# Transformer layer: three attention branches, gated mixing, FFN, gated final addition

A Trainium2 kernel in Tile, and a series of changes to it. Each change is traced through the code, then its result is given.

The kernel runs one layer for 256 tokens of width 2048: input projections, the fox, nsa and dsa attention branches, a gated mix, two layer norms, a feed-forward block of width 5632 and a gated final addition. `gemm` streams weights by DMA from the sync queue into `raw`, splits them into F32R `hi` and `lo` tiles with ScalarE and VectorE, and accumulates three products per k-tile in PSUM banks from `acc`. The attention pieces are Python generators in `side`; `tick()` runs after each `gemm` round and lets up to three of them issue their next instructions, which use PSUM banks from `scp`. On-chip data sits in pools with fixed slot counts, a slot being taken at a tile's first write and freed after its last reader. The framework places the waits between writers and readers of each tile.

## The inputs

The reference program's inputs, by name, type and shape:

~~~text
x: float32 [1, 256, 2048]
p: float32 [1, 1, 256, 256]
w_in: float32 [1, 2048, 11874]
fox_f_bias: float32 [1, 6]
nsa_pe_k: float32 [1, 32, 128]
nsa_pe_v: float32 [1, 32, 128]
nsa_cmp_k1: float32 [1, 4096, 256]
nsa_cmp_k2: float32 [1, 256, 128]
nsa_cmp_v1: float32 [1, 4096, 256]
nsa_cmp_v2: float32 [1, 256, 128]
dsa_kv_norm: float32 [1, 256]
dsa_kv_up: float32 [1, 256, 256]
w_br_fox: float32 [1, 768, 2048]
w_br_nsa: float32 [1, 512, 2048]
w_br_dsa: float32 [1, 768, 2048]
w_out: float32 [1, 2048, 2048]
ln1_g: float32 [1, 2048]
ln1_b: float32 [1, 2048]
w_ffn_in: float32 [1, 2048, 11264]
w_ffn_out: float32 [1, 5632, 2048]
ln2_g: float32 [1, 2048]
ln2_b: float32 [1, 2048]
w_ple_in: float32 [1, 256, 2048]
w_ple_gate: float32 [1, 2048, 2048]
~~~

## The kernel

This version passes the check below.

~~~python
import math
from contextlib import ExitStack
import numpy as np
import concourse.bass as bass
import concourse.tile as tile
from concourse import mybir
from concourse._compat import with_exitstack
F32 = mybir.dt.float32
F32R = mybir.dt.float32r
AF = mybir.ActivationFunctionType
ALU = mybir.AluOpType
P = 128
S = 256
DM = 2048
KT = DM // P
DFF = 5632
HD = 128
SCALE = HD ** -0.5
ALPHA = 2.0 ** 0.25
NEG = -1e30
BIG = 3e38
WIDTH, TICKS, YS, YC = 3, 3, 2, 2
LONG1, LONG2, LONG3 = 8, 7, 5
WARM = 9
NCMP = 15
PSUM = bass.MemoryType.PSUM
_W = [
    ("fox_q", 768), ("fox_k", 768), ("fox_v", 768), ("fox_f", 6),
    ("nsa_q", 512), ("nsa_kc", 128), ("nsa_vc", 128), ("nsa_ks", 128), ("nsa_vs", 128),
    ("nsa_kw", 128), ("nsa_vw", 128), ("nsa_g", 12),
    ("dsa_q", 768), ("dsa_ckv", 256), ("idx_q", 1024), ("idx_k", 64), ("idx_w", 16),
    ("gate", 6144),
]
_OFF, _o = {}, 0
for _n, _w in _W:
    _OFF[_n] = (_o, _w)
    _o += _w
def _cols(name, a=0, b=None):
    o, w = _OFF[name]
    return (o + a, o + (w if b is None else b))
CHUNKS = {
    "c1": [_cols("dsa_ckv"), _cols("nsa_kc"), _cols("idx_k"), _cols("idx_w"), _cols("fox_f"), _cols("nsa_g")],
    "c2": [_cols("idx_q", 0, 512)],
    "c3": [_cols("idx_q", 512, 1024)],
    "c4": [_cols("dsa_q", 0, 512)],
    "c5": [_cols("dsa_q", 512, 768), _cols("nsa_ks"), _cols("nsa_kw")],
    "c6": [_cols("nsa_q", 0, 384), _cols("nsa_vc")],
    "c7": [_cols("nsa_q", 384, 512), _cols("nsa_vs"), _cols("nsa_vw")],
}
for _h in range(6):
    CHUNKS[f"f{_h}"] = [_cols(n, _h * HD, (_h + 1) * HD) for n in ("fox_q", "fox_k", "fox_v")]
CONST = {}
def _const_array():
    parts, at = [], 0
    def add(name, a):
        nonlocal at
        full = np.zeros((P, a.shape[1]), np.float32)
        full[: a.shape[0]] = a
        CONST[name] = (at, a.shape[1])
        at += a.shape[1]
        parts.append(full)
    i = np.arange(P)
    causal = np.where(i[None, :] <= i[:, None], 0.0, NEG).astype(np.float32)
    def tables(dim):
        inv = np.float32(1.0) / (np.float32(10000.0) ** (np.arange(0, dim, 2, dtype=np.float32) / np.float32(dim)))
        ang = np.arange(S, dtype=np.float32)[:, None] * inv[None, :].astype(np.float32)
        return np.cos(ang).astype(np.float32), np.sin(ang).astype(np.float32)
    c, s = tables(HD)
    ci, si = tables(64)
    add("ident", np.eye(P, dtype=np.float32))
    for h in range(2):
        add(f"icos{h}", np.concatenate([ci[h * P:(h + 1) * P]] * 2, 1))
        add(f"isin{h}", si[h * P:(h + 1) * P])
    add("tri", (i[:, None] <= i[None, :]).astype(np.float32))
    CONST["first"] = (0, at)
    for h in range(2):
        add(f"cos{h}", np.concatenate([c[h * P:(h + 1) * P]] * 2, 1))
        add(f"sin{h}", s[h * P:(h + 1) * P])
    CONST["second"] = (0, at)
    add("mask", np.concatenate([causal, np.zeros((P, P), np.float32), causal], 1))
    ends = np.arange(NCMP) * 16 + 31
    add("cosc", np.concatenate([c[ends]] * 2, 1))
    add("sinc", s[ends])
    ok = (ends[None, :] <= np.arange(S)[:, None]).astype(np.float32)
    for h in range(2):
        add(f"cmask{h}", np.where(ok[h * P:(h + 1) * P] > 0, 0.0, NEG).astype(np.float32))
    for h in range(2):
        add(f"cok{h}", ok[h * P:(h + 1) * P])
    add("two", np.concatenate([np.eye(NCMP, dtype=np.float32)] * 2, 0))
    return np.concatenate(parts, 1)
_CONSTS = _const_array()
@with_exitstack
def build(ctx: ExitStack, tc: tile.TileContext, A: dict):
    nc = tc.nc
    PE, DVE, ACT, POOL = nc.tensor, nc.vector, nc.scalar, nc.gpsimd
    keep = ctx.enter_context(tc.tile_pool(name="keep", bufs=1))
    wp = ctx.enter_context(tc.tile_pool(name="wp", bufs=4))
    k4 = ctx.enter_context(tc.tile_pool(name="k4", bufs=16))
    gp = ctx.enter_context(tc.tile_pool(name="gp", bufs=3))
    acc = ctx.enter_context(tc.tile_pool(name="acc", bufs=4, space=PSUM))
    scp = ctx.enter_context(tc.tile_pool(name="scp", bufs=4, space=PSUM))
    ident = keep.tile([P, P], F32, name="ident")
    def acc_tile():
        return acc.tile([P, 512], F32, name="acc")
    def sc_tile():
        return scp.tile([P, 512], F32, name="sc")
    def halves(src, hi, lo):
        ACT.activation(hi, src, AF.Copy)
        DVE.tensor_sub(lo, src, hi.bitcast(F32))
    def weight_group(src, nk, w, pool=None):
        raw = wp.tile([P, 1024], F32, name="raw", bufs=3)
        if pool is None:
            hi = wp.tile([P, 1024], F32R, name="whi")
            lo = wp.tile([P, 1024], F32R, name="wlo")
        else:
            hi, lo = (pool.tile([P, 1024], F32R, name=f"w{x}4", tag="k4") for x in "hl")
        n = nk * w
        nc.sync.dma_start(raw[:, :n].rearrange("p (k w) -> p k w", k=nk), src)
        halves(raw[:, :n], hi[:, :n], lo[:, :n])
        v = lambda t: t[:, :n].rearrange("p (k w) -> p k w", k=nk)
        return v(hi), v(lo)
    side, now, newest = [], [0], [None]
    def add(gen, *after):
        task = {"gen": gen, "after": after, "done": False, "at": 0}
        side.append(task)
        return task
    def tick():
        now[0] += 1
        active = [t for t in side if all(u["done"] for u in t["after"])][:WIDTH]
        for t in [t for t in active if t["at"] <= now[0]][:TICKS]:
            try:
                t["at"] = now[0] + (next(t["gen"]) or 1)
            except StopIteration:
                t["done"] = True
                side.remove(t)
    def gemm(src, X, kt, w, sizes=(), spare=(), between=None, parts=1):
        ps = [acc_tile() for _ in range(1 + parts)]
        cols = [[(ps[0][:, :w], slice(0, w))], []]
        for i in range(parts):
            cols[1].append((ps[1 + i][:, :w // parts], slice(i * w // parts, (i + 1) * w // parts)))
        nk = 1
        while nk * 2 * w <= 1024 and nk < 8:
            nk *= 2
        rest, at = list(sizes), 0
        while at < kt:
            W = []
            sizes = rest.pop(0) if rest else [nk]
            many = len(sizes) > 4
            for g, n in enumerate(sizes):
                n = min(n, kt - at)
                pool = spare[g] if many and g < len(spare) else None
                hi, lo = weight_group(src[:, at:at + n, :], n, w, pool)
                W.append((at, n, hi, lo))
                at += n
            newest[0] = lo
            for half in range(2):
                if half and not rest and at == kt and between:
                    between(ps)
                c = slice(half * P, (half + 1) * P)
                for o, d in cols[half]:
                    for k0, n, hi, lo in W:
                        for k in range(k0, k0 + n):
                            xh, xl = X(k)
                            h, l = hi[:, k - k0, d], lo[:, k - k0, d]
                            PE.matmul(o, xh[:, c], h, start=(k == 0), stop=False)
                            PE.matmul(o, xl[:, c], h, start=False, stop=False)
                            PE.matmul(o, xh[:, c], l, start=False, stop=(k == kt - 1))
            tick()
        return ps
    class Halves:
        def __init__(self, *pools):
            self.t = []
            for pool in pools:
                self.add(pool)
        def add(self, pool):
            self.t.append(tuple(pool.tile([P, 4, S], F32R, name=f"k4{x}", tag="k4") for x in "hl"))
        def __call__(self, k):
            h, l = self.t[k // 4]
            return h[:, k % 4, :], l[:, k % 4, :]
        def put(self, k, n, half, src, hi_from=None):
            h, l = self.t[k // 4]
            c = slice(half * P, (half + 1) * P)
            halves(src, h[:, k % 4:k % 4 + n, c], l[:, k % 4:k % 4 + n, c])
    def to_dmajor(X, k0, src, half):
        tp = sc_tile()
        for i in range(4):
            PE.transpose(tp[:, i * P:(i + 1) * P], src[:, i * P:(i + 1) * P], ident)
        X.put(k0, 4, half, tp.rearrange("p (n t) -> p n t", n=4))
    def g_tile():
        return gp.tile([P, 2, 512], F32, name="g", tag="g")
    def gates(n):
        G = {}
        for b, name in enumerate(("fox", "nsa", "dsa")):
            ps = gemm(A["gate"][b * 4 + n], X, KT, 512)
            G[name] = g_tile()
            for h in range(2):
                ACT.activation(G[name][:, h, :], ps[h], AF.Sigmoid)
        return G
    with ExitStack() as at:
        ka = at.enter_context(tc.tile_pool(name="ka", bufs=7))
        cp = at.enter_context(tc.tile_pool(name="cp", bufs=1))
        tm = at.enter_context(tc.tile_pool(name="tm", bufs=2))
        sm = at.enter_context(tc.tile_pool(name="sm", bufs=4))
        ones = cp.tile([P, P], F32, name="ones")
        DVE.memset(ones, 1.0)
        pw = sc_tile()
        for _ in range(WARM):
            PE.matmul(pw[:, :P], ones, ones, start=True, stop=True)
        X = Halves(*[k4] * 4)
        x_at = [0]
        def load_x(k):
            while x_at[0] <= k:
                k0 = x_at[0]
                n = 1 if k0 < 2 else 2
                raw = tm.tile([P, 2, S], F32, name="ra", bufs=4)
                nc.sync.dma_start(raw[:, :n], A["xT"][:, k0:k0 + n, :])
                h, l = X.t[k0 // 4]
                b = slice(k0 % 4, k0 % 4 + n)
                halves(raw[:, :n], h[:, b, :], l[:, b, :])
                x_at[0] = k0 + n
        def X_first(k):
            load_x(k)
            return X(k)
        cst = cp.tile([P, _CONSTS.shape[1]], F32, name="cst")
        C = {n: cst[:, a:a + w] for n, (a, w) in CONST.items()}
        gkv = cp.tile([P, 256], F32, name="gkv")
        fbias = cp.tile([P, 6], F32, name="fbias")
        peT = cp.tile([P, 2, 32], F32, name="peT")
        kvup = cp.tile([P, 2, 256], F32, name="kvup")
        cmp2 = cp.tile([P, 2, 2, P], F32, name="cmp2")
        half_c = cp.tile([P, 2], F32, name="half_c")
        n1, n2 = CONST["first"][1], CONST["second"][1]
        def load(tile, src, part=None):
            t = tile if part is None else tile[:, part]
            corner = t
            while len(corner.shape) > 2:
                corner = corner[:, 0]
            POOL.tensor_copy(corner[:1, :1], newest[0].bitcast(F32)[:1, 0, :1])
            nc.sync.dma_start(t, src if part is None else src[:, part])
        def load_first():
            load(cst, A["consts"], slice(0, n1))
            load(gkv, A["dsa_kv_norm"].partition_broadcast(P))
            load(fbias, A["fox_f_bias"].partition_broadcast(P))
            DVE.tensor_copy(ident, C["ident"])
            POOL.memset(half_c, -0.5)
        def load_rest():
            load(kvup, A["kvup"])
            yield
            load(cst, A["consts"], slice(n1, n2))
            yield 3
            load(cst, A["consts"], slice(n2, cst.shape[1]))
            yield 3
            load(peT, A["peT"])
            load(cmp2, A["cmp2"])
        def bc_heads(t, nh):
            return t.unsqueeze(1).broadcast_to([t.shape[0], nh, t.shape[1]])
        def rope(src, nh, d, cos, sin, out):
            n = src.shape[0]
            h = d // 2
            tb = tm.tile([P, 512], F32, name="rb", bufs=1)
            s3 = src.rearrange("p (n d) -> p n d", n=nh)
            o3 = out.rearrange("p (n d) -> p n d", n=nh)
            b3 = tb[:n, :nh * d].rearrange("p (n d) -> p n d", n=nh)
            DVE.tensor_tensor(o3, s3, bc_heads(cos, nh), op=ALU.mult)
            DVE.tensor_tensor(b3[:, :, :h], s3[:, :, h:], bc_heads(sin, nh), op=ALU.mult)
            DVE.tensor_tensor(b3[:, :, h:], s3[:, :, :h], bc_heads(sin, nh), op=ALU.mult)
            DVE.tensor_sub(o3[:, :, :h], o3[:, :, :h], b3[:, :, :h])
            DVE.tensor_add(o3[:, :, h:], o3[:, :, h:], b3[:, :, h:])
        def transposed(src, dst, copy=None):
            n = src.shape[1] // P
            tp = sc_tile()
            for i in range(n):
                PE.transpose(tp[:, i * P:(i + 1) * P], src[:, i * P:(i + 1) * P], ident)
            (copy or ACT.copy)(dst, tp[:, :n * P].rearrange("p (n t) -> p n t", n=n))
        def softmax(qT, kT, mask, gate, out):
            ps = sc_tile()
            PE.matmul(ps[:, 0:P], qT[:, 0:P], kT[:, 0:P], start=True, stop=True)
            PE.matmul(ps[:, P:384], qT[:, P:S], kT, start=True, stop=True)
            p = tm.tile([P, 384], F32, name="p", bufs=3)
            nm = sm.tile([P, 2], F32, name="nm")
            rs = sm.tile([P, 2], F32, name="rs")
            for h, c in enumerate((slice(0, P), slice(P, 384))):
                DVE.tensor_tensor_reduce(p[:, c], ps[:, c], mask[:, c], scale=-SCALE, scalar=BIG,
                                         op0=ALU.add, op1=ALU.min, accum_out=nm[:, h:h + 1])
                ACT.activation(p[:, c], p[:, c], AF.Exp, bias=nm[:, h:h + 1], scale=-1.0,
                               accum_out=rs[:, h:h + 1])
            rr = sm.tile([P, 2], F32, name="rr")
            DVE.reciprocal(rr, rs)
            if gate is not None:
                DVE.tensor_mul(rr, rr, gate)
            for h, c in enumerate((slice(0, P), slice(P, 384))):
                DVE.tensor_scalar(p[:, c], p[:, c], rr[:, h:h + 1], None, op0=ALU.mult)
            yield YS
            tp = sc_tile()
            for i in range(3):
                PE.transpose(tp[:, i * P:(i + 1) * P], p[:, i * P:(i + 1) * P], ident)
            ACT.copy(out, tp[:, :384])
        def probs():
            return tm.tile([P, 384], F32, name="pT", bufs=4)
        def values(po, v, pT, start, stop):
            PE.matmul(po[:, 0:S], v(0), pT[:, 0:S], start=start, stop=False)
            PE.matmul(po[:, P:S], v(1), pT[:, S:384], start=False, stop=stop)
        def put_o(hl, po):
            halves(po[:, :S], *hl)
        def chunk(name, **kw):
            w = sum(b - a for a, b in CHUNKS[name])
            return gemm(A["att_" + name], kw.pop("x", X), KT, w, **kw)
        hs = [slice(0, P), slice(P, S)]
        nsT = ka.tile([P, 4, S], F32, name="nsT", tag="ka")
        dkT = ka.tile([P, 4, S], F32, name="dkT", tag="ka")
        vt = ka.tile([P, 2, 512], F32, name="vt", tag="ka")
        ssq = cp.tile([P, 2], F32, name="ssq")
        rms = cp.tile([P, 2], F32, name="rms")
        zs = cp.tile([P, 2, 98], F32, name="zs")
        g_nsa = cp.tile([P, 12, 2], F32, name="g_nsa")
        cum = cp.tile([P, 2, 6], F32, name="cum")
        lf = cp.tile([P, 4, 2, 6], F32, name="lf")
        sel = cp.tile([P, 384], F32, name="sel")
        work = cp.tile([P, 384], F32, name="work")
        cmpv = cp.tile([NCMP, P], F32, name="cmpv")
        cmpk = cp.tile([P, NCMP], F32, name="cmpk")
        pc8 = cp.tile([P, 8, NCMP], F32, name="pc8")
        mx = cp.tile([P, 3, 8], F32, name="mx")
        O = Halves(*[k4] * 4)
        blk = [None, None]
        R = {}
        def ra():
            return tm.tile([P, 512], F32, name="ra", bufs=4)
        def rc():
            return tm.tile([P, P], F32, name="rc")
        def after_c1(ps):
            for h in range(2):
                ACT.copy(zs[:, h, :], ps[h][:, 384:482])
            junk = ra()
            for h in range(2):
                ACT.activation(junk[:, :256], ps[h][:, :256], AF.Square, accum_out=ssq[:, h:h + 1])
            DVE.tensor_scalar(rms, ssq, 1.0 / 256.0, 1e-6, op0=ALU.mult, op1=ALU.add)
            POOL.tensor_tensor(rms, rms, half_c, op=ALU.pow)
            ts = []
            for h in range(2):
                t = ra()
                ACT.copy(t[:, 256:384], ps[h][:, 256:384])
                rope(zs[:, h, :64], 1, 64, C[f"icos{h}"], C[f"isin{h}"], t[:, 384:448])
                POOL.tensor_copy(t[:, 448:512], t[:, 384:448])
                DVE.scalar_tensor_tensor(t[:, :256], ps[h][:, :256], rms[:, h:h + 1], gkv, op0=ALU.mult, op1=ALU.mult)
                ts.append(t)
            yield YC
            nT = ka.tile([P, 4, S], F32, name="nT", tag="ka")
            for h in range(2):
                tp = sc_tile()
                for i in range(4):
                    PE.transpose(tp[:, i * P:(i + 1) * P], ts[h][:, i * P:(i + 1) * P], ident)
                tv = tp.rearrange("p (n t) -> p n t", n=4)
                ACT.copy(nT[:, 0:2, hs[h]], tv[:, 0:2, :])
                DVE.tensor_copy(nsT[:, 2, hs[h]], tv[:, 2, :])
                DVE.tensor_copy(dkT[:, 3, hs[h]], tv[:, 3, :])
                yield
            DVE.tensor_scalar(zs[:, :, 64:80], zs[:, :, 64:80], 1.0 / 32.0, None, op0=ALU.mult)
            for h in range(2):
                pk = sc_tile()
                for k in range(2):
                    PE.matmul(pk[:, :256], nT[:, k, hs[h]], kvup[:, k, :], start=(k == 0), stop=(k == 1))
                t = rc()
                rope(pk[:, :P], 1, P, C[f"cos{h}"], C[f"sin{h}"], t[:, :P])
                ACT.copy(vt[:, h, 256:384], pk[:, P:256])
                yield
                transposed(t[:, :P], dkT[:, 2:3, hs[h]])
            ACT.activation(g_nsa, zs[:, :, 86:98].rearrange("p h g -> p g h"), AF.Exp, scale=-1.0)
            DVE.tensor_scalar(g_nsa, g_nsa, 1.0, None, op0=ALU.add)
            DVE.reciprocal(g_nsa, g_nsa)
            for h in range(2):
                DVE.tensor_add(lf[:, 0, h, :], zs[:, h, 80:86], fbias)
            ACT.activation(lf[:, 1], lf[:, 0], AF.Abs)
            ACT.activation(lf[:, 2], lf[:, 1], AF.Exp, scale=-1.0)
            ACT.activation(lf[:, 2], lf[:, 2], AF.Ln, bias=1.0)
            DVE.scalar_tensor_tensor(lf[:, 3], lf[:, 0], 0.0, lf[:, 2], op0=ALU.min, op1=ALU.subtract)
            yield
            pc = sc_tile()
            PE.matmul(pc[:, 0:6], C["tri"], lf[:, 3, 0, :], start=True, stop=True)
            PE.matmul(pc[:, 6:12], ones, lf[:, 3, 0, :], start=True, stop=False)
            PE.matmul(pc[:, 6:12], C["tri"], lf[:, 3, 1, :], start=False, stop=True)
            DVE.tensor_scalar(cum, pc[:, :12].rearrange("p (h n) -> p h n", h=2), math.sqrt(HD), None, op0=ALU.mult)
        def values_c(ps):
            t = ra()
            for h in range(2):
                ACT.copy(t[:, hs[h]], ps[h][:, 384:512])
            yield
            tp = sc_tile()
            for h in range(2):
                PE.transpose(tp[:, hs[h]], t[:, hs[h]], ident)
            ACT.copy(nsT[:, 3, :], tp[:, :S])
        def blocks(j):
            raw = nsT[:, 2 + j, :]
            win = bass.AP(tensor=raw.tensor, offset=raw.offset, ap=[list(raw.ap[0]), [1, 32], [16, NCMP]])
            a = ra()[:, :32 * NCMP].rearrange("p (l c) -> p l c", l=32)
            DVE.tensor_tensor(a, win, peT[:, j, :].unsqueeze(2).broadcast_to([P, 32, NCMP]), op=ALU.add)
            b = ka.tile([P, 32, 2 * NCMP], F32R, name=f"blk{j}", tag="ka")
            halves(a, b[:, :, :NCMP], b[:, :, NCMP:])
            blk[j] = b
        def queries(ps, nh, d, dst):
            w = nh * d
            pre = "i" if d == 64 else ""
            ts = []
            for h in range(2):
                t = ra()
                rope(ps[h][:, :w], nh, d, C[f"{pre}cos{h}"], C[f"{pre}sin{h}"], t[:, :w])
                ts.append(t)
            yield
            for h in range(2):
                transposed(ts[h][:, :w], dst(h))
                yield
        def key_queries(ps):
            ts = []
            for h in range(2):
                t = ra()
                rope(ps[h], 4, P, C[f"cos{h}"], C[f"sin{h}"], t)
                ts.append(t)
            yield
            for h in range(2):
                tp = sc_tile()
                for i in range(4):
                    PE.transpose(tp[:, i * P:(i + 1) * P], ts[h][:, i * P:(i + 1) * P], ident)
                tv = tp.rearrange("p (n t) -> p n t", n=4)
                ACT.copy(dkT[:, 0:2, hs[h]], tv[:, 0:2, :])
                DVE.tensor_copy(nsT[:, 0:2, hs[h]], tv[:, 2:4, :])
                yield
        def index_scores(i, q):
            if i == 0:
                POOL.tensor_copy(work, C["mask"])
            for j in range(4):
                ts = []
                for e in range(2):
                    r = slice(e * 64, (e + 1) * 64)
                    pi = sc_tile()
                    PE.matmul(pi[:, 0:P], q[r, j, 0:P], dkT[r, 3, 0:P], start=True, stop=True)
                    PE.matmul(pi[:, P:384], q[r, j, P:S], dkT[r, 3, :], start=True, stop=True)
                    t = tm.tile([P, 384], F32, name="ri")
                    ACT.activation(t[:, :384], pi[:, :384], AF.Relu)
                    head = 2 * (4 * i + j) + e
                    for h, c in enumerate((slice(0, P), slice(P, 384))):
                        DVE.scalar_tensor_tensor(work[:, c], t[:, c], zs[:, h, 64 + head:65 + head], work[:, c],
                                                 op0=ALU.mult, op1=ALU.add)
                yield
        def choose():
            m8 = sm.tile([P, 8], F32, name="m8")
            for c in (slice(0, P), slice(P, 384)):
                for r in range(8):
                    DVE.max(m8, work[:, c])
                    DVE.match_replace(out=work[:, c], in_to_replace=m8, in_values=work[:, c], imm_value=-BIG)
                    if r % 4 == 3:
                        yield
            DVE.tensor_scalar(sel, work, -2e38, NEG, op0=ALU.is_gt, op1=ALU.mult)
            DVE.tensor_tensor(sel, sel, C["mask"], op=ALU.min)
        def dsa_head(n, qT):
            pT = probs()
            yield from softmax(qT, dkT[:, 2, :], sel, None, pT)
            yield
            po = sc_tile()
            values(po, lambda b: vt[:, b, 256:384], pT, True, True)
            put_o(O(10 + n), po)
        def compress(j):
            blocks(j)
            yield
            ph = sc_tile()
            for g in range(8):
                hi, lo = weight_group(A["cmp1"][j, :, g * 4:(g + 1) * 4, :], 4, 256)
                for l in range(4):
                    b = blk[j][:, g * 4 + l, :]
                    first, last = g == 0 and l == 0, g == 7 and l == 3
                    PE.matmul(ph[:2 * NCMP, :256], b, hi[:, l, :], start=first, stop=False)
                    PE.matmul(ph[:2 * NCMP, :256], b, lo[:, l, :], start=False, stop=last)
                yield
            hid = tm.tile([2 * NCMP, 256], F32, name="hid", bufs=1)
            ACT.copy(hid, ph[:2 * NCMP, :256])
            yield
            pg = sc_tile()
            for n in range(2):
                PE.matmul(pg[:, n * 16:n * 16 + NCMP], hid[:, n * P:(n + 1) * P], C["two"][:2 * NCMP, :],
                          start=True, stop=True)
            x = sm.tile([P, 2, NCMP], F32, name="gx")
            u = sm.tile([P, 2, NCMP], F32, name="gu")
            DVE.tensor_copy(x, pg[:, :32].rearrange("p (n c) -> p n c", n=2)[:, :, :NCMP])
            DVE.tensor_mul(u, x, x)
            DVE.tensor_mul(u, u, x)
            DVE.scalar_tensor_tensor(u, u, 0.044715, x, op0=ALU.mult, op1=ALU.add)
            ACT.activation(u, u, AF.Tanh, scale=math.sqrt(2.0 / math.pi))
            DVE.tensor_scalar(u, u, 1.0, 0.5, op0=ALU.add, op1=ALU.mult)
            DVE.tensor_mul(u, u, x)
            yield
            pv = sc_tile()
            for n in range(2):
                PE.matmul(pv[:NCMP, :P], u[:, n, :], cmp2[:, j, n, :], start=(n == 0), stop=(n == 1))
            if j == 1:
                DVE.tensor_copy(cmpv, pv[:NCMP, :P])
                return
            t = rc()
            rope(pv[:NCMP, :P], 1, P, C["cosc"][:NCMP, :], C["sinc"][:NCMP, :], t[:NCMP, :P])
            yield
            tp = sc_tile()
            PE.transpose(tp[:, :NCMP], t[:NCMP, :P], ident[:NCMP, :NCMP])
            DVE.tensor_copy(cmpk, tp[:, :NCMP])
        def compressed_probs(nq):
            pv8 = sc_tile()[:, :128].rearrange("p (n c) -> p n c", c=16)
            for n in range(4):
                for h in range(2):
                    PE.matmul(pv8[:, 2 * n + h, :NCMP], nq[:, n, hs[h]], cmpk, start=True, stop=True)
            for h in range(2):
                DVE.tensor_tensor(pc8[:, h::2, :], pv8[:, h::2, :NCMP], bc_heads(C[f"cmask{h}"], 4), op=ALU.add)
            DVE.tensor_reduce(mx[:, 0], pc8, axis=mybir.AxisListType.X, op=ALU.max)
            DVE.tensor_tensor(pc8, pc8, mx[:, 0].unsqueeze(2).broadcast_to([P, 8, NCMP]), op=ALU.subtract)
            ACT.activation(pc8, pc8, AF.Exp, scale=SCALE)
            DVE.tensor_reduce(mx[:, 1], pc8, axis=mybir.AxisListType.X, op=ALU.add)
            DVE.reciprocal(mx[:, 2], mx[:, 1])
            m2 = mx[:, 2].rearrange("p (n h) -> p n h", h=2)
            DVE.tensor_tensor(m2, m2, g_nsa[:, 0::3, :], op=ALU.mult)
            DVE.tensor_tensor(pc8, pc8, mx[:, 2].unsqueeze(2).broadcast_to([P, 8, NCMP]), op=ALU.mult)
            for h in range(2):
                DVE.tensor_tensor(pc8[:, h::2, :], pc8[:, h::2, :], bc_heads(C[f"cok{h}"], 4), op=ALU.mult)
            yield
        def nsa_head(n, nq):
            pa, pb = probs(), probs()
            yield from softmax(nq[:, n, :], nsT[:, 0, :], C["mask"], g_nsa[:, 3 * n + 1, :], pa)
            yield
            yield from softmax(nq[:, n, :], nsT[:, 1, :], C["mask"], g_nsa[:, 3 * n + 2, :], pb)
            tp = sc_tile()
            for h in range(2):
                PE.transpose(tp[:NCMP, hs[h]], pc8[:, 2 * n + h, :], ident)
            pcT = tm.tile([NCMP, S], F32, name="pcT")
            DVE.tensor_copy(pcT, tp[:NCMP, :S])
            yield
            po = sc_tile()
            values(po, lambda b: vt[:, b, 0:P], pa, True, False)
            values(po, lambda b: vt[:, b, P:256], pb, False, False)
            PE.matmul(po[:, :S], cmpv, pcT, start=False, stop=True)
            put_o(O(n), po)
        def fox_head(n, ps):
            t = tm.tile([P, 2, 256], F32, name="rf")
            fq = ka.tile([P, 3, S], F32, name="fq", bufs=2)
            fv = fq[:, 2, :].rearrange("p (h d) -> p h d", h=2)
            for h in range(2):
                ACT.copy(t[:, h, :], ps[h][:, :256])
                ACT.copy(fv[:, h, :], ps[h][:, 256:384])
            yield
            for h in range(2):
                transposed(t[:, h, :], fq[:, 0:2, hs[h]])
            tp = sc_tile()
            for h in range(2):
                PE.transpose(tp[:, hs[h]], cum[:, h, n:n + 1].to_broadcast([P, P]), ident)
            bias = tm.tile([P, 384], F32, name="fb")
            DVE.scalar_tensor_tensor(bias[:, :P], tp[:, :P], cum[:, 0, n:n + 1], C["mask"][:, :P],
                                     op0=ALU.subtract, op1=ALU.add, reverse0=True)
            DVE.scalar_tensor_tensor(bias[:, P:], tp[:, :S], cum[:, 1, n:n + 1], C["mask"][:, P:],
                                     op0=ALU.subtract, op1=ALU.add, reverse0=True)
            yield
            pT = probs()
            yield from softmax(fq[:, 0, :], fq[:, 1, :], bias, None, pT)
            yield
            po = sc_tile()
            values(po, lambda b: fv[:, b, :], pT, True, True)
            put_o(O(4 + n), po)
        def run(gen, *after):
            n = next(gen) or 1
            t = add(gen, *after)
            t["at"] = now[0] + n
            return t
        def later_load():
            yield 7
            load_first()
        T = {}
        lf_task = add(later_load())
        ps = chunk("c1", x=X_first, sizes=[[1], [1]])
        assert lf_task["done"]
        T["c1"] = run(after_c1(ps))
        lc = add(load_rest())
        iq = []
        for i in range(2):
            ps = chunk(f"c{2 + i}")
            q = ka.tile([P, 4, S], F32, name="iq", tag="ka")
            T[f"q{i}"] = run(queries(ps, 8, 64, lambda h, q=q: q[:, :, hs[h]]))
            T[f"i{i}"] = add(index_scores(i, q), T[f"q{i}"], T["c1"], lc)
        T["choose"] = add(choose(), T["i0"], T["i1"])
        T["k"] = add(compress(0), T["c1"], lc)
        ps = chunk("c4")
        dq = ka.tile([P, 4, S], F32, name="dq", tag="ka")
        T["dq"] = run(queries(ps, 4, P, lambda h: dq[:, :, hs[h]]))
        for n in range(4):
            add(dsa_head(n, dq[:, n, :]), T["dq"], T["choose"], T["c1"])
        ps = chunk("c6")
        T["vc"] = run(values_c(ps))
        nq = ka.tile([P, 4, S], F32, name="nq", tag="ka")
        T["nq"] = run(queries(ps, 3, P, lambda h: nq[:, 0:3, hs[h]]))
        T["v"] = add(compress(1), T["k"], T["vc"])
        ps = chunk("c5")
        T["kq"] = run(key_queries(ps))
        for n in range(2):
            add(dsa_head(4 + n, dkT[:, n, :]), T["kq"], T["choose"])
        ps = chunk("c7")
        for h in range(2):
            ACT.copy(vt[:, h, 0:256], ps[h][:, P:384])
        T["nq3"] = run(queries(ps, 1, P, lambda h: nq[:, 3:4, hs[h]]))
        T["pc"] = add(compressed_probs(nq), T["nq"], T["nq3"], T["k"])
        for n in range(4):
            add(nsa_head(n, nq), T["pc"], T["kq"], T["v"])
        for n in range(6):
            ps = chunk(f"f{n}")
            run(fox_head(n, ps))
        G0 = gates(0)
        while side:
            tick()
    k4b = ctx.enter_context(tc.tile_pool(name="k4b", bufs=14))
    yp = ctx.enter_context(tc.tile_pool(name="yp", bufs=8))
    st = ctx.enter_context(tc.tile_pool(name="st", bufs=2))
    ep = ctx.enter_context(tc.tile_pool(name="ep", bufs=2))
    mixT = Halves()
    for n in range(4):
        G = gates(n) if n else G0
        mix = None
        for name, kt, k0 in (("dsa", 6, 10), ("nsa", 4, 0), ("fox", 6, 4)):
            ps = gemm(A["br_" + name][n], lambda k: O(k0 + k), kt, 512)
            g = G[name]
            for h in range(2):
                DVE.tensor_mul(g[:, h, :], g[:, h, :], ps[h])
                if mix is not None:
                    DVE.tensor_add(g[:, h, :], g[:, h, :], mix[:, h, :])
            mix = g
        mixT.add(k4b)
        for h in range(2):
            to_dmajor(mixT, 4 * n, mix[:, h, :], h)
    Y = [[yp.tile([P, 512], F32, name="y") for _ in range(4)] for _ in range(2)]
    mhalf = keep.tile([P, 1], F32, name="mhalf")
    POOL.memset(mhalf, -0.5)
    def residual(n, h, ps, old, stats):
        DVE.scalar_tensor_tensor(Y[h][n], old, ALPHA, ps[h], op0=ALU.mult, op1=ALU.add)
        DVE.bn_stats(stats[h][:, n, :], Y[h][n])
    def new_stats():
        return [st.tile([P, 4, 6], F32, name=f"stats{h}") for h in range(2)]
    def params(g, b, pool):
        out = []
        for n in range(4):
            t = pool.tile([P, 2, 512], F32, name="gb", tag="k4")
            for i, a in enumerate((g, b)):
                nc.gpsimd.dma_start(t[:, i, :], A[a][n * 512:(n + 1) * 512].partition_broadcast(P))
            out.append(t)
        return out
    def gated_input(pool, at, ep):
        pT = tuple(pool.tile([P, 2, S], F32R, name=f"pT{x}", tag="k4") for x in "hl")
        pr = g_tile()
        nc.sync.dma_start(pr[:, 0, :], A["pT"].rearrange("p k t -> p (k t)"))
        halves(pr[:, 0, :], pT[0].rearrange("p k t -> p (k t)"), pT[1].rearrange("p k t -> p (k t)"))
        for n in range(at, at + 2):
            ps = gemm(A["ple_in"][n], lambda k: (pT[0][:, k, :], pT[1][:, k, :]), 2, 512)
            e = ep.tile([P, 2, 512], F32, name="ple", tag="k4")
            for h in range(2):
                ACT.copy(e[:, h, :], ps[h])
            E.append(e)
    def layer_norm(h, stats, gb, T):
        mv = st.tile([P, 2], F32, name="mv")
        rstd = st.tile([P, 1], F32, name="rstd")
        DVE.bn_aggr(mv, stats[h])
        DVE.tensor_scalar(rstd, mv[:, 1:2], 1e-5, None, op0=ALU.add)
        POOL.tensor_tensor(rstd, rstd, mhalf, op=ALU.pow)
        for n in range(4):
            y = Y[h][n]
            DVE.scalar_tensor_tensor(y, y, mv[:, 0:1], gb[n][:, 0, :], op0=ALU.subtract, op1=ALU.mult)
            DVE.scalar_tensor_tensor(y, y, rstd, gb[n][:, 1, :], op0=ALU.mult, op1=ALU.add)
            to_dmajor(T, 4 * n, y, h)
    def add_and_norm(src, X, kt, old, params_of, extra, T, long, spare):
        stats = new_stats()
        for n in range(4):
            o = old(n)
            if n < 3:
                ps = gemm(src[n], X, kt, 512)
                for h in range(2):
                    residual(n, h, ps, o[h], stats)
                if n == 1:
                    gb = params_of()
                    extra()
                continue
            def first_half(ps):
                residual(n, 0, ps, o[0], stats)
                T()
                layer_norm(0, stats, gb, T.x)
            ps = gemm(src[n], X, kt, 512, [[2]] * (kt // 2 - long) + [[2] * long], spare, first_half)
            residual(n, 1, ps, o[1], stats)
            layer_norm(1, stats, gb, T.x)
    class Later:
        def __init__(self, pool):
            self.x, self.pool = Halves(), pool
        def __call__(self):
            for _ in range(4):
                self.x.add(self.pool)
    def x_tile(n):
        t = k4b.tile([P, 2, 512], F32, name="xt", tag="k4")
        nc.sync.dma_start(t, A["x"][:, :, n * 512:(n + 1) * 512].rearrange("h p c -> p h c"))
        return t[:, 0, :], t[:, 1, :]
    E = []
    later = Later(k4)
    add_and_norm(A["w_out"], mixT, KT, x_tile, lambda: params("ln1_g", "ln1_b", k4b),
                 lambda: gated_input(k4, 0, ep), later, LONG1, [k4] * (LONG1 - 4))
    hT = later.x
    actT = Halves()
    for c in range(11):
        ps = gemm(A["ffn_in"][c], hT, KT, 512, sizes=[[2] * LONG3] if c == 0 else (), spare=[k4b] * (LONG3 - 4))
        a = g_tile()
        for h in range(2):
            ACT.activation(a[:, h, :], ps[h], AF.Silu)
        ps = gemm(A["ffn_in"][11 + c], hT, KT, 512)
        actT.add(k4 if 3 <= c < 7 else k4b)
        for h in range(2):
            DVE.tensor_mul(a[:, h, :], a[:, h, :], ps[h])
            to_dmajor(actT, 4 * c, a[:, h, :], h)
    later = Later(k4)
    add_and_norm(A["ffn_out"], actT, 44, lambda n: (Y[0][n], Y[1][n]), lambda: params("ln2_g", "ln2_b", k4),
                 lambda: gated_input(k4, 2, k4), later, LONG2, [k4b] * (LONG2 - 4))
    h2T = later.x
    for n in range(4):
        kw = {}
        if n == 0:
            kw = dict(sizes=[[2] * LONG3], spare=[k4b] * (LONG3 - 4))
        elif n == 3:
            kw = dict(sizes=[[2]] * 5 + [[2, 2, 2]], parts=2)
        ps = gemm(A["ple_gate"][n], h2T, KT, 512, **kw)
        s = g_tile()
        w = 512 // (len(ps) - 1)
        for h, c, o in [(0, slice(0, 512), ps[0])] + [(1, slice(i * w, (i + 1) * w), o) for i, o in enumerate(ps[1:])]:
            ACT.activation(s[:, h, c], o[:, :c.stop - c.start], AF.Sigmoid)
            DVE.tensor_mul(s[:, h, c], s[:, h, c], E[n][:, h, c])
            DVE.tensor_add(s[:, h, c], s[:, h, c], Y[h][n][:, c])
            nc.sync.dma_start(A["out"][h, :, n * 512 + c.start:n * 512 + c.stop], s[:, h, c])
def _tiles(w, width):
    k, n = w.shape
    return np.ascontiguousarray(w.reshape(k // P, P, n // width, width).transpose(2, 1, 0, 3))
def _pack(i):
    i = {n: np.asarray(a) for n, a in i.items()}
    w_in = i["w_in"][0]
    d = {}
    for name, cols in CHUNKS.items():
        w = np.concatenate([w_in[:, a:b] for a, b in cols], 1)
        d["att_" + name] = _tiles(w, w.shape[1])[0]
    a, b = _cols("gate")
    d["gate"] = _tiles(w_in[:, a:b], 512)
    for n in ("fox", "nsa", "dsa"):
        d["br_" + n] = _tiles(i["w_br_" + n][0], 512)
    for n in ("out", "ffn_in", "ffn_out", "ple_in", "ple_gate"):
        d["w_out" if n == "out" else n] = _tiles(i["w_" + n][0], 512)
    x = i["x"][0]
    d["x"] = x.reshape(2, P, DM)
    d["xT"] = _tiles(np.ascontiguousarray(x.T), S)[0]
    d["pT"] = _tiles(np.ascontiguousarray(i["p"][0, 0].T), S)[0]
    d["peT"] = np.stack([i["nsa_pe_k"][0].T, i["nsa_pe_v"][0].T], 1)
    d["cmp1"] = np.stack([i[f"nsa_cmp_{n}1"][0].reshape(32, P, 256).transpose(1, 0, 2) for n in "kv"], 0)
    d["cmp2"] = np.stack([i[f"nsa_cmp_{n}2"][0].reshape(2, P, P).transpose(1, 0, 2) for n in "kv"], 1)
    d["kvup"] = i["dsa_kv_up"][0].reshape(2, P, 256).transpose(1, 0, 2)
    for n in ("dsa_kv_norm", "fox_f_bias", "ln1_g", "ln1_b", "ln2_g", "ln2_b"):
        d[n] = i[n][0]
    d["consts"] = _CONSTS
    return {n: np.ascontiguousarray(a) for n, a in d.items()}
def kernel(**inputs):
    import concourse.bacc as bacc
    from concourse.bass_utils import run_bass_kernel_spmd
    nc = bacc.Bacc("TRN2", target_bir_lowering=False, num_devices=1)
    arrays = _pack(inputs)
    A = {n: nc.dram_tensor(n, a.shape, mybir.dt.from_np(a.dtype), kind="ExternalInput").ap() for n, a in arrays.items()}
    A["out"] = nc.dram_tensor("out", (2, P, DM), F32, kind="ExternalOutput").ap()
    with tile.TileContext(nc) as tc:
        build(tc, A)
    r = run_bass_kernel_spmd(nc, [arrays], core_ids=[0])
    return r.results[0]["out"].reshape(1, S, DM)
~~~

## The check

Each version is built for the chip and then run in the instruction-level simulator with its race detector on. The run must end, and the outputs must be finite and agree with the reference within bounds. A version can fail by a data race (a PSUM bank conflict among them), a semaphore race, a deadlock, NaN or inf, wrong values, a read of memory that it has not written, or a refusal by the build. The simulator fills memory that was never written with NaN and refuses most reads of bytes that still belong to an earlier tile. Tile gives a tile its slot at its first write; tiles of one tag take their slots in the order in which the code first writes them, while other ready work may be reordered; a deadlock over slots is found when the kernel is built.

## Change 1, to the kernel above

This one passes the check and is taken as given; a later change starts from it.

~~~diff
--- before.py
+++ after.py
@@ -167,6 +167,83 @@
                             PE.matmul(o, xh[:, c], l, start=False, stop=(k == kt - 1))
             tick()
         return ps
+    class Forms:
+        def __init__(self, pool, pairs):
+            self.pairs, self.t, self.pool = pairs, {}, pool
+        def put(self, p, X):
+            t = self.pool.tile([P, 2, 4, P], F32R, name="xf", tag="k4")
+            self.t[p] = t
+            k = 2 * p % 4
+            h, l = (t[:, k:k + 2, :].bitcast(F32) for t in X.t[p // 2])
+            s = self.pool.tile([P, 8, P], F32, name="xs", tag="k4")
+            raw = s[:, 4:8, :].rearrange("p (k h) t -> p k (h t)", k=2)
+            DVE.tensor_add(raw, h, l)
+            a = [[raw[:, k, h * P:(h + 1) * P] for k in range(2)] for h in range(2)]
+            DVE.tensor_add(s[:, 0, :], a[1][0], a[1][1])
+            DVE.tensor_sub(s[:, 1, :], s[:, 0, :], a[0][0])
+            DVE.tensor_sub(s[:, 2, :], a[1][0], a[0][0])
+            DVE.tensor_sub(s[:, 3, :], a[0][1], s[:, 1, :])
+            halves(s[:, 0:4, :], t[:, 0], t[:, 1])
+        def __call__(self, p, j):
+            return self.t[p][:, 0, j, :], self.t[p][:, 1, j, :]
+    def pair_gemm(a, b, X, F, kt, pool, banks):
+        own, other = banks
+        c = [[own() for _ in range(2)] for _ in range(2)]
+        m = {}
+        hs = [slice(0, P), slice(P, S)]
+        np_, last = kt // 2, max(F.pairs)
+        def product(o, x, w, first=False, stop=False):
+            (xh, xl), (h, l) = x, w
+            PE.matmul(o, xh, h, start=first, stop=False)
+            PE.matmul(o, xl, h, start=False, stop=False)
+            PE.matmul(o, xh, l, start=False, stop=stop)
+        def split(src, name, pool, n, **kw):
+            hi, lo = (pool.tile([P, n, 512], F32R, name=f"w{name}{x}", tag=f"w{name}{x}", **kw) for x in ("hi", "lo"))
+            halves(src, hi, lo)
+            return [(hi[:, i, :], lo[:, i, :]) for i in range(n)]
+        for p in range(np_):
+            raw = pool.tile([P, 4, 512], F32, name="raw8", bufs=3)
+            nc.sync.dma_start(raw[:, 0:2, :], b[:, 2 * p:2 * p + 2, :])
+            nc.sync.dma_start(raw[:, 2:4, :], a[:, 2 * p:2 * p + 2, :])
+            x = [[tuple(t[:, hs[h]] for t in X(2 * p + k)) for k in range(2)] for h in range(2)]
+            if p not in F.pairs:
+                w = [split(raw[:, 2:4, :], "", wp, 2), split(raw[:, 0:2, :], "", wp, 2)]
+                for h in range(2):
+                    for j in range(2):
+                        for k in range(2):
+                            product(c[h][j], x[h][k], w[j][k], p == 0 and k == 0, p == np_ - 1 and k == 1)
+                tick()
+                continue
+            t = [wp.tile([P, 1024], F32, name="raw", bufs=3).rearrange("p (k w) -> p k w", k=2) for _ in range(2)]
+            DVE.tensor_tensor(t[0], raw[:, 0:1, :].broadcast_to([P, 2, 512]), raw[:, 1:3, :], op=ALU.subtract)
+            DVE.tensor_sub(t[1][:, 0, :], raw[:, 1, :], t[0][:, 1, :])
+            DVE.tensor_sub(t[1][:, 1, :], raw[:, 3, :], t[1][:, 0, :])
+            b22, b11, b21 = split(raw[:, 1:4, :], "d", pool, 3, bufs=1)
+            t3, t1 = split(t[0], "t", pool, 2)
+            t2, t4 = split(t[1], "t", pool, 2)
+            first, stop = not m, p == last
+            for n in (1, 5, 6, 7):
+                if first:
+                    m[n] = other()
+            product(m[1], x[0][0], b11, first, stop)
+            product(c[0][0], x[0][1], b21)
+            product(c[0][1], F(p, 3), b22)
+            product(m[7], F(p, 2), t3, first, stop)
+            product(m[5], F(p, 0), t1, first, stop)
+            product(m[6], F(p, 1), t2, first, stop)
+            product(c[1][0], x[1][1], t4)
+            if stop:
+                e = [g_tile(), g_tile()]
+                ACT.copy(e[0][:, 0, :], m[1])
+                DVE.tensor_add(e[0][:, 1, :], e[0][:, 0, :], m[6])
+                DVE.tensor_add(e[1][:, 0, :], e[0][:, 1, :], m[7])
+                DVE.tensor_add(e[1][:, 1, :], e[1][:, 0, :], m[5])
+                DVE.tensor_add(e[0][:, 1, :], e[0][:, 1, :], m[5])
+            tick()
+        for h in range(2):
+            for j in range(2):
+                DVE.tensor_add(e[h][:, j, :], e[h][:, j, :], c[h][j])
+        return e
     class Halves:
         def __init__(self, *pools):
             self.t = []
@@ -181,11 +258,15 @@
             h, l = self.t[k // 4]
             c = slice(half * P, (half + 1) * P)
             halves(src, h[:, k % 4:k % 4 + n, c], l[:, k % 4:k % 4 + n, c])
-    def to_dmajor(X, k0, src, half):
-        tp = sc_tile()
+    def to_dmajor(X, k0, src, half, raw=None, bank=None):
+        tp = (bank or sc_tile)()
         for i in range(4):
             PE.transpose(tp[:, i * P:(i + 1) * P], src[:, i * P:(i + 1) * P], ident)
-        X.put(k0, 4, half, tp.rearrange("p (n t) -> p n t", n=4))
+        tp = tp.rearrange("p (n t) -> p n t", n=4)
+        if X is not None:
+            X.put(k0, 4, half, tp)
+        if raw is not None:
+            raw(half, k0, tp)
     def g_tile():
         return gp.tile([P, 2, 512], F32, name="g", tag="g")
     def gates(n):
~~~

## Change 2, on top of change 1

~~~diff
--- before.py
+++ after.py
@@ -22,6 +22,8 @@
 WIDTH, TICKS, YS, YC = 3, 3, 2, 2
 LONG1, LONG2, LONG3 = 8, 7, 5
 WARM = 9
+SEVEN = (2, 4, 6)
+STAY, AHEAD = 2, 1
 NCMP = 15
 PSUM = bass.MemoryType.PSUM
 _W = [
@@ -86,7 +88,7 @@
         add(f"cmask{h}", np.where(ok[h * P:(h + 1) * P] > 0, 0.0, NEG).astype(np.float32))
     for h in range(2):
         add(f"cok{h}", ok[h * P:(h + 1) * P])
-    add("two", np.concatenate([np.eye(NCMP, dtype=np.float32)] * 2, 0))
+    add("four", np.concatenate([np.eye(32, NCMP, dtype=np.float32)] * 4, 0))
     return np.concatenate(parts, 1)
 _CONSTS = _const_array()
 @with_exitstack
@@ -473,10 +475,9 @@
         def blocks(j):
             raw = nsT[:, 2 + j, :]
             win = bass.AP(tensor=raw.tensor, offset=raw.offset, ap=[list(raw.ap[0]), [1, 32], [16, NCMP]])
-            a = ra()[:, :32 * NCMP].rearrange("p (l c) -> p l c", l=32)
-            DVE.tensor_tensor(a, win, peT[:, j, :].unsqueeze(2).broadcast_to([P, 32, NCMP]), op=ALU.add)
-            b = ka.tile([P, 32, 2 * NCMP], F32R, name=f"blk{j}", tag="ka")
-            halves(a, b[:, :, :NCMP], b[:, :, NCMP:])
+            b = ka.tile([P, 32, 32], F32, name=f"blk{j}", tag="ka")
+            POOL.memset(b[:, :, NCMP:], 0.0)
+            DVE.tensor_tensor(b[:, :, :NCMP], win, peT[:, j, :].unsqueeze(2).broadcast_to([P, 32, NCMP]), op=ALU.add)
             blk[j] = b
         def queries(ps, nh, d, dst):
             w = nh * d
@@ -543,20 +544,24 @@
             blocks(j)
             yield
             ph = sc_tile()
-            for g in range(8):
-                hi, lo = weight_group(A["cmp1"][j, :, g * 4:(g + 1) * 4, :], 4, 256)
-                for l in range(4):
-                    b = blk[j][:, g * 4 + l, :]
-                    first, last = g == 0 and l == 0, g == 7 and l == 3
-                    PE.matmul(ph[:2 * NCMP, :256], b, hi[:, l, :], start=first, stop=False)
-                    PE.matmul(ph[:2 * NCMP, :256], b, lo[:, l, :], start=False, stop=last)
+            for g in range(0, 8, 2):
+                ws = []
+                for i in range(2):
+                    w = g_tile().rearrange("p a (b n) -> p (a b) n", n=256)
+                    nc.sync.dma_start(w, A["cmp1"][j, :, (g + i) * 4:(g + i + 1) * 4, :])
+                    ws.append(w)
                 yield
-            hid = tm.tile([2 * NCMP, 256], F32, name="hid", bufs=1)
-            ACT.copy(hid, ph[:2 * NCMP, :256])
+                for i in range(2):
+                    for l in range(4):
+                        PE.matmul(ph[32 * l:32 * (l + 1), :256], blk[j][:, (g + i) * 4 + l, :], ws[i][:, l, :],
+                                  start=(g + i == 0), stop=(g + i == 7), tile_position=(0, 32 * l))
+                yield
+            hid = tm.tile([P, 256], F32, name="hid", bufs=1)
+            ACT.copy(hid, ph[:, :256])
             yield
             pg = sc_tile()
             for n in range(2):
-                PE.matmul(pg[:, n * 16:n * 16 + NCMP], hid[:, n * P:(n + 1) * P], C["two"][:2 * NCMP, :],
+                PE.matmul(pg[:, n * 16:n * 16 + NCMP], hid[:, n * P:(n + 1) * P], C["four"],
                           start=True, stop=True)
             x = sm.tile([P, 2, NCMP], F32, name="gx")
             u = sm.tile([P, 2, NCMP], F32, name="gu")
@@ -688,10 +693,12 @@
         G0 = gates(0)
         while side:
             tick()
-    k4b = ctx.enter_context(tc.tile_pool(name="k4b", bufs=14))
     yp = ctx.enter_context(tc.tile_pool(name="yp", bufs=8))
     st = ctx.enter_context(tc.tile_pool(name="st", bufs=2))
     ep = ctx.enter_context(tc.tile_pool(name="ep", bufs=2))
+    dram = ctx.enter_context(tc.tile_pool(name="dram", bufs=10, space=bass.MemoryType.DRAM))
+    part = ctx.enter_context(ExitStack())
+    k4b = part.enter_context(tc.tile_pool(name="k4b", bufs=14))
     mixT = Halves()
     for n in range(4):
         G = gates(n) if n else G0
@@ -745,7 +752,7 @@
             DVE.scalar_tensor_tensor(y, y, mv[:, 0:1], gb[n][:, 0, :], op0=ALU.subtract, op1=ALU.mult)
             DVE.scalar_tensor_tensor(y, y, rstd, gb[n][:, 1, :], op0=ALU.mult, op1=ALU.add)
             to_dmajor(T, 4 * n, y, h)
-    def add_and_norm(src, X, kt, old, params_of, extra, T, long, spare):
+    def add_and_norm(src, X, kt, old, params_of, extra, T, long, spare, first=None):
         stats = new_stats()
         for n in range(4):
             o = old(n)
~~~

The change makes `compress` run plain fp32 matmuls on four column tiles of `ph`, with a zero-padded `blk`, weights in `g_tile()` buffers and the constant `four`, and rearranges the later pools. Two things are to be checked: whether all 128 rows of `ph` are defined and `four` sums exactly the right ones, and whether the three `gp` slots serve both `compress` and the tiles that `gates(0)` holds.

`ph[32 * l:32 * (l + 1), :256]` with `l` from 0 to 3 covers rows 0 to 127. `blk[j]` has 32 columns: 15 from `DVE.tensor_tensor` and 17 zeroed by `POOL.memset(b[:, :, NCMP:], 0.0)`. Each slice has its own `start=(g + i == 0)`. The Trainium skill's page "PSUM — Partial Sum Buffer" says that a start clears written-bits only in the 32-partition quadrants it writes, so four starts in one bank stay apart. All 128 rows are defined, the padding as zero. `four` stacks four `np.eye(32, NCMP)`, so column c adds rows c, 32 + c, 64 + c and 96 + c, the four partial sums.

`compress` writes two `g_tile()` buffers, yields, then reads them, and `T["v"]` follows `T["k"]`. Chunk `c1` makes 9 ticks, every later chunk 8. `compress(0)` takes 13 calls on ticks 26 to 38, `compress(1)` 12 calls on ticks 44 to 55. `gates(0)` begins after tick 105 and first writes a kept tile after tick 113, when all three slots are free.

Verdict: it passes the check.

Result: the version passed the check.

## Change 3, on top of change 2

~~~diff
--- before.py
+++ after.py
@@ -757,7 +757,7 @@
         for n in range(4):
             o = old(n)
             if n < 3:
-                ps = gemm(src[n], X, kt, 512)
+                ps = gemm(src[n], first if first and n == 0 else X, kt, 512)
                 for h in range(2):
                     residual(n, h, ps, o[h], stats)
                 if n == 1:
@@ -787,19 +787,58 @@
                  lambda: gated_input(k4, 0, ep), later, LONG1, [k4] * (LONG1 - 4))
     hT = later.x
     actT = Halves()
-    for c in range(11):
-        ps = gemm(A["ffn_in"][c], hT, KT, 512, sizes=[[2] * LONG3] if c == 0 else (), spare=[k4b] * (LONG3 - 4))
-        a = g_tile()
+    def first_chunk():
+        g = g_tile()
+        ps = gemm(A["ffn_in"][0], hT, KT, 512, sizes=[[2] * LONG3], spare=[k4b] * (LONG3 - 4))
         for h in range(2):
-            ACT.activation(a[:, h, :], ps[h], AF.Silu)
-        ps = gemm(A["ffn_in"][11 + c], hT, KT, 512)
-        actT.add(k4 if 3 <= c < 7 else k4b)
+            ACT.activation(g[:, h, :], ps[h], AF.Silu)
+        ps = gemm(A["ffn_in"][11], hT, KT, 512)
         for h in range(2):
-            DVE.tensor_mul(a[:, h, :], a[:, h, :], ps[h])
-            to_dmajor(actT, 4 * c, a[:, h, :], h)
+            DVE.tensor_mul(g[:, h, :], g[:, h, :], ps[h])
+        return [g[:, h, :] for h in range(2)]
+    def next_chunk(c, pool, banks):
+        e = pair_gemm(A["ffn_in"][c], A["ffn_in"][11 + c], hT, F, KT, pool, banks)
+        for h in range(2):
+            ACT.activation(e[h][:, 0, :], e[h][:, 0, :], AF.Silu)
+            DVE.tensor_mul(e[h][:, 0, :], e[h][:, 0, :], e[h][:, 1, :])
+        return [e[h][:, 0, :] for h in range(2)]
+    spilled = {}
+    def keep_act(c, g, bank):
+        if c < STAY:
+            actT.add(k4)
+            put, done = actT, None
+        else:
+            t = k4.tile([P, 4, S], F32, name="act", tag="k4")
+            put, done = None, lambda h, k0, tp: ACT.copy(t[:, :, h * P:(h + 1) * P], tp)
+        for h in range(2):
+            yield 1
+            to_dmajor(put, 4 * c, g[h], h, done, bank)
+        if c >= STAY:
+            spilled[c] = dram.tile([P, 4, S], F32, name="actd")
+            nc.sync.dma_start(spilled[c], t)
+    def on_the_side(gen):
+        add(gen)["at"] = now[0] + next(gen)
+    g = first_chunk()
+    part.close()
+    with tc.tile_pool(name="fw", bufs=2) as fw:
+        F = Forms(k4, SEVEN)
+        on_the_side(keep_act(0, g, acc_tile))
+        for p in SEVEN:
+            F.put(p, hT)
+        for c in range(1, 11):
+            banks = (sc_tile, acc_tile) if c % 2 else (acc_tile, sc_tile)
+            on_the_side(keep_act(c, next_chunk(c, fw, banks), banks[0]))
+    k4b = ctx.enter_context(tc.tile_pool(name="k4c", bufs=14))
+    def act_first(k):
+        for c in range(len(actT.t), min(k // 4 + AHEAD + 1, 11)):
+            raw = g_tile().rearrange("p h (k t) -> p (h k) t", t=S)
+            nc.sync.dma_start(raw, spilled[c])
+            actT.add(k4 if c < 4 else k4b)
+            halves(raw, *actT.t[c])
+        return actT(k)
     later = Later(k4)
     add_and_norm(A["ffn_out"], actT, 44, lambda n: (Y[0][n], Y[1][n]), lambda: params("ln2_g", "ln2_b", k4),
-                 lambda: gated_input(k4, 2, k4), later, LONG2, [k4b] * (LONG2 - 4))
+                 lambda: gated_input(k4, 2, k4), later, LONG2, [k4b] * (LONG2 - 4), first=act_first)
     h2T = later.x
     for n in range(4):
         kw = {}
~~~

The change computes ten of the eleven FFN chunks with `pair_gemm`, spills most activations to DRAM through `keep_act`, and reloads them in `act_first`. Two things are to be checked: whether the tiles live across `pair_gemm`, `Forms` and `keep_act` fit the slots of `k4`, `gp`, `acc` and `scp` in first-write order, and whether each `spilled[c]` is fully stored before `act_first` reads it.

`hT` holds 8 of 16 `k4` slots and `F.put` fills three `xf` tiles; its `xs` tiles end at `halves`. `keep_act` adds four tiles for c below `STAY`, which makes 15, and the sixteenth serves one `act` tile until its store ends. `e` takes two of three `gp` slots at p = 6; the previous chunk's tiles were last read in the ticks after p = 0 and p = 1. `own` fills four banks at p = 0 and `other` four at p = 2. `keep_act` draws from `banks[0]`, the next chunk's `other` pool, before p = 2. No tile needs a slot held by a later one.

The store of `spilled[c]` follows both `to_dmajor` calls. The Trainium skill's page "DMA: Bandwidth & Descriptors" says that only the completion semaphore orders two DMAs; both name the tile `spilled[c]`, so the load waits for the store. `act_first` loads c = 2 at k = 4 and c = 10 at k = 36, while the last store is issued after the second round, k = 2 and 3.

Verdict: it passes the check.

Result: the version passed the check.

## Change 4, to the kernel above

~~~diff
--- before.py
+++ after.py
@@ -392,10 +392,9 @@
         def blocks(j):
             raw = nsT[:, 2 + j, :]
             win = bass.AP(tensor=raw.tensor, offset=raw.offset, ap=[list(raw.ap[0]), [1, 32], [16, NCMP]])
-            a = ra()[:, :32 * NCMP].rearrange("p (l c) -> p l c", l=32)
-            DVE.tensor_tensor(a, win, peT[:, j, :].unsqueeze(2).broadcast_to([P, 32, NCMP]), op=ALU.add)
-            b = ka.tile([P, 32, 2 * NCMP], F32R, name=f"blk{j}", tag="ka")
-            halves(a, b[:, :, :NCMP], b[:, :, NCMP:])
+            b = ka.tile([P, 32, 32], F32, name=f"blk{j}", tag="ka")
+            POOL.memset(b[:, :, NCMP:], 0.0)
+            DVE.tensor_tensor(b[:, :, :NCMP], win, peT[:, j, :].unsqueeze(2).broadcast_to([P, 32, NCMP]), op=ALU.add)
             blk[j] = b
         def queries(ps, nh, d, dst):
             w = nh * d
~~~

The change makes `blocks` store `blk` as one fp32 tile of 32 columns, with columns from `NCMP` on set to zero, in place of high and low F32R halves. Two things are to be checked: whether every column of `b` is written before `compress` reads it, and whether the dtype and column count of `blk[j]` suit the matmuls into `ph[:2 * NCMP, :256]` with `hi` and `lo`.

`POOL.memset(b[:, :, NCMP:], 0.0)` writes columns 15 to 31 of `b`, and `DVE.tensor_tensor` into `b[:, :, :NCMP]` writes columns 0 to 14. Both stand in `blocks(j)`, which `compress` calls ahead of its first `yield` and of every matmul. The tile takes 32 × 32 × 4 = 4096 bytes per partition, as `nsT` in the same `ka` tag does. Every column is written before it is read.

`compress` takes `b = blk[j][:, g * 4 + l, :]`, now 128 partitions by 32 columns of F32, beside F32R `hi` and `lo`. Its output `ph[:2 * NCMP, :256]` has 2 × 15 = 30 rows. The Trainium skill's page "TensorE: Matmul & The Clock Gate" gives the product as `lhsT.T @ rhs`, so 32 stationary columns need 32 output rows, whatever the dtypes.

In a tick inside `chunk("c4")`, `compress(0)` makes its second call: `ph` is requested, `weight_group` issues its load, and `PE.matmul(ph[:2 * NCMP, :256], b, hi[:, l, :], start=first, stop=False)` offers 32 rows for 30, which the build refuses.

Verdict: the build refuses it.

Result: the version was refused by the build.

~~~text
AssertionError: matmul output partition dimension mismatch: expected 32 (lhsT free dimension), but got 30
  line 307, in chunk: return gemm(A["att_" + name], kw.pop("x", X), KT, w, **kw)
  line 168, in gemm: tick()
  line 132, in tick: t["at"] = now[0] + (next(t["gen"]) or 1)
  line 469, in compress: PE.matmul(ph[:2 * NCMP, :256], b, hi[:, l, :], start=first, stop=False)
~~~
